# Final RMS norm overlapped with the last expert, with the last expert's rows merged and stored separately

A Trainium2 kernel in raw Bass, reviewed for correctness before it was run.

## The reference

~~~python
import math
import jax, jax.numpy as jnp
from jax import lax
import numpy as np
D_MODEL = 1024
BATCH = 1
SEQ = 128
DEPTH = 1
DEC_BATCH = 1
DEC_SEQ = 1024
PAST_LEN = 128
GRID_W = 64
D_MIX = D_MODEL
D_POOL = D_MIX // 2
D_LRU = D_MIX - D_POOL
D_IN = D_POOL + 2 * D_LRU
POOL_WINDOWS = (2, 4, 8, 16)
N_POOL_GROUPS = len(POOL_WINDOWS)
POOL_GROUP_W = D_POOL // N_POOL_GROUPS
N_LRU_HEADS = 8
LRU_HEAD_DIM = D_LRU // N_LRU_HEADS
CONV_W = 4
CONV_LEFT = CONV_W // 2
LRU_C = 8.0
N_EXPERTS = 16
EC_FACTOR = 2
D_EXPERT = 1024
N_MOD = 6
EPS = 1e-6
kernel_name = "hybrid_pool_rglru_ec_diffusion_step"
def _rmsnorm(x, g):
    xf = x.astype(jnp.float32)
    y = xf * lax.rsqrt(jnp.mean(xf * xf, axis=-1, keepdims=True) + EPS)
    return (y * g.astype(jnp.float32)).astype(x.dtype)
def _window_mean(u, w, axis):
    u0 = jnp.moveaxis(u, axis, 0)
    L = u0.shape[0]
    uf = u0.astype(jnp.float32)
    cs = jnp.concatenate([jnp.zeros_like(uf[:1]), jnp.cumsum(uf, axis=0)], axis=0)
    t = jnp.arange(L)
    lo = jnp.clip(t - w // 2, 0, L)
    hi = jnp.clip(t + (w - w // 2), 0, L)
    cnt = (hi - lo).astype(jnp.float32).reshape((L,) + (1,) * (u0.ndim - 1))
    m = (cs[hi] - cs[lo]) / cnt
    return jnp.moveaxis(m.astype(u.dtype), 0, axis)
def _pool_mixer(u, rows, w_pool, pool_scale):
    B, L, _ = u.shape
    ug = u.reshape(B, L, N_POOL_GROUPS, POOL_GROUP_W)
    outs = []
    for g, w in enumerate(POOL_WINDOWS):
        x_g = ug[:, :, g, :]
        if rows is None:
            m = _window_mean(x_g, w, 1)
        else:
            grid = x_g.reshape(B, rows, GRID_W, POOL_GROUP_W)
            m = _window_mean(_window_mean(grid, w, 2), w, 1).reshape(B, L, POOL_GROUP_W)
        outs.append(m - x_g)
    d = jnp.stack(outs, axis=2)
    y = jnp.einsum('blgc,gcd->blgd', d, w_pool).reshape(B, L, D_POOL)
    return y * pool_scale
def _conv_centred(x, w_conv, b_conv):
    L = x.shape[1]
    xp = jnp.pad(x, ((0, 0), (CONV_LEFT, CONV_W - 1 - CONV_LEFT), (0, 0)))
    y = b_conv
    for k in range(CONV_W):
        y = y + w_conv[k] * xp[:, k:k + L, :]
    return y
def _lin_combine(e1, e2):
    a1, b1 = e1
    a2, b2 = e2
    return a1 * a2, a2 * b1 + b2
def _rglru(xc, w_a, b_a, w_x, b_x, lam, h0, reverse):
    B, L, C = xc.shape
    xh = xc.reshape(B, L, N_LRU_HEADS, LRU_HEAD_DIM)
    r = jax.nn.sigmoid(jnp.einsum('blhi,hij->blhj', xh, w_a) + b_a).reshape(B, L, C)
    i = jax.nn.sigmoid(jnp.einsum('blhi,hij->blhj', xh, w_x) + b_x).reshape(B, L, C)
    log_a = -LRU_C * r.astype(jnp.float32) * jax.nn.softplus(-lam.astype(jnp.float32))
    a = jnp.exp(log_a)
    mult = jnp.sqrt(jnp.maximum(-jnp.expm1(2.0 * log_a), 0.0))
    b = mult * (i * xc).astype(jnp.float32)
    A, Bc = lax.associative_scan(_lin_combine, (a, b), axis=1, reverse=reverse)
    return A * h0.astype(jnp.float32)[:, None, :] + Bc
def _ec_moe(h, w_router, w_exp_gate, w_exp_up, w_exp_down):
    B, L, D = h.shape
    N = B * L
    flat = h.reshape(N, D)
    aff = jax.nn.softmax(jnp.einsum('nd,de->ne', flat, w_router).astype(jnp.float32), axis=-1)
    cap = EC_FACTOR * N // N_EXPERTS
    g, idx = lax.top_k(aff.T, cap)
    xs = flat[idx]
    hid = jax.nn.silu(jnp.einsum('ecd,edf->ecf', xs, w_exp_gate)) * jnp.einsum('ecd,edf->ecf', xs, w_exp_up)
    out = jnp.einsum('ecf,efd->ecd', hid, w_exp_down) * g[..., None].astype(h.dtype)
    y = jnp.zeros((N, D), h.dtype).at[idx.reshape(-1)].add(out.reshape(-1, D))
    return y.reshape(B, L, D)
def _layer(x, mod, h0, rows, p, want_state):
    shift1, scale1, gate1, shift2, scale2, gate2 = jnp.split(mod, N_MOD, axis=-1)
    hn = _rmsnorm(x, p['g_norm_mix']) * (1 + scale1) + shift1
    proj = jnp.einsum('bld,dk->blk', hn, p['w_in'])
    u_pool = proj[..., :D_POOL]
    u_lru = proj[..., D_POOL:D_POOL + D_LRU]
    u_gate = proj[..., D_POOL + D_LRU:]
    y_pool = _pool_mixer(u_pool, rows, p['w_pool'], p['pool_scale'])
    xc = _conv_centred(u_lru, p['w_conv'], p['b_conv'])
    hf = _rglru(xc, p['w_gate_a'][0], p['b_gate_a'][0], p['w_gate_x'][0], p['b_gate_x'][0], p['lru_lambda'][0], h0[:, 0], False)
    hb = _rglru(xc, p['w_gate_a'][1], p['b_gate_a'][1], p['w_gate_x'][1], p['b_gate_x'][1], p['lru_lambda'][1], h0[:, 1], True)
    y_lru = jax.nn.gelu(u_gate) * (hf + hb).astype(x.dtype)
    mix = jnp.einsum('blk,kd->bld', jnp.concatenate([y_pool, y_lru], axis=-1), p['w_out'])
    x = x + gate1 * mix
    hn2 = _rmsnorm(x, p['g_norm_ffn']) * (1 + scale2) + shift2
    x = x + gate2 * _ec_moe(hn2, p['w_router'], p['w_exp_gate'], p['w_exp_up'], p['w_exp_down'])
    if want_state:
        st = jnp.stack([hf[:, -1], hb[:, 0]], axis=1).astype(x.dtype)
        return x, st
    return x, None
def setup_inputs(seed: int = 0) -> dict:
    key = jax.random.key(seed)
    ks = jax.random.split(key, 32)
    f32 = jnp.float32
    nrm = lambda k, shape, s: jax.random.normal(k, shape, f32) * s
    u = jax.random.uniform(ks[20], (DEPTH, 2, D_LRU), f32, 0.9, 0.999)
    sig = u ** (1.0 / LRU_C)
    lam = jnp.log(sig) - jnp.log1p(-sig)
    return {
        'x_prompt': nrm(ks[0], (BATCH, SEQ, D_MODEL), 1.0),
        'x_sample': nrm(ks[1], (DEC_BATCH, DEC_SEQ, D_MODEL), 1.0),
        'state_rglru': nrm(ks[2], (DEC_BATCH, DEPTH, 2, D_LRU), 0.5),
        'c': nrm(ks[3], (DEC_BATCH, D_MODEL), 1.0),
        'c_ctx': nrm(ks[4], (D_MODEL,), 1.0),
        'w_mod': nrm(ks[5], (DEPTH, D_MODEL, N_MOD * D_MODEL), 0.5 * D_MODEL ** -0.5),
        'b_mod': nrm(ks[6], (DEPTH, N_MOD * D_MODEL), 0.01),
        'g_norm_mix': 1.0 + nrm(ks[7], (DEPTH, D_MODEL), 0.02),
        'g_norm_ffn': 1.0 + nrm(ks[8], (DEPTH, D_MODEL), 0.02),
        'w_in': nrm(ks[9], (DEPTH, D_MODEL, D_IN), D_MODEL ** -0.5),
        'w_pool': nrm(ks[10], (DEPTH, N_POOL_GROUPS, POOL_GROUP_W, POOL_GROUP_W), POOL_GROUP_W ** -0.5),
        'pool_scale': 0.5 + nrm(ks[11], (DEPTH, D_POOL), 0.1),
        'w_conv': nrm(ks[12], (DEPTH, CONV_W, D_LRU), CONV_W ** -0.5),
        'b_conv': nrm(ks[13], (DEPTH, D_LRU), 0.01),
        'w_gate_a': nrm(ks[14], (DEPTH, 2, N_LRU_HEADS, LRU_HEAD_DIM, LRU_HEAD_DIM), LRU_HEAD_DIM ** -0.5),
        'b_gate_a': nrm(ks[15], (DEPTH, 2, N_LRU_HEADS, LRU_HEAD_DIM), 0.01),
        'w_gate_x': nrm(ks[16], (DEPTH, 2, N_LRU_HEADS, LRU_HEAD_DIM, LRU_HEAD_DIM), LRU_HEAD_DIM ** -0.5),
        'b_gate_x': nrm(ks[17], (DEPTH, 2, N_LRU_HEADS, LRU_HEAD_DIM), 0.01),
        'lru_lambda': lam,
        'w_out': nrm(ks[18], (DEPTH, D_MIX, D_MODEL), D_MIX ** -0.5),
        'w_router': nrm(ks[19], (DEPTH, D_MODEL, N_EXPERTS), D_MODEL ** -0.5),
        'w_exp_gate': nrm(ks[21], (DEPTH, N_EXPERTS, D_MODEL, D_EXPERT), D_MODEL ** -0.5),
        'w_exp_up': nrm(ks[22], (DEPTH, N_EXPERTS, D_MODEL, D_EXPERT), D_MODEL ** -0.5),
        'w_exp_down': nrm(ks[23], (DEPTH, N_EXPERTS, D_EXPERT, D_MODEL), D_EXPERT ** -0.5),
        'g_final': 1.0 + nrm(ks[24], (D_MODEL,), 0.02),
    }
def reference(x_prompt, x_sample, state_rglru, c, c_ctx, w_mod, b_mod, g_norm_mix, g_norm_ffn, w_in, w_pool, pool_scale, w_conv, b_conv, w_gate_a, b_gate_a, w_gate_x, b_gate_x, lru_lambda, w_out, w_router, w_exp_gate, w_exp_up, w_exp_down, g_final):
    B = x_prompt.shape[0]
    rows = x_sample.shape[1] // GRID_W
    h0_ctx = jnp.zeros((B, 2, D_LRU), x_prompt.dtype)
    xp = x_prompt
    xs = x_sample
    states = []
    for l in range(DEPTH):
        p = {
            'g_norm_mix': g_norm_mix[l], 'g_norm_ffn': g_norm_ffn[l], 'w_in': w_in[l],
            'w_pool': w_pool[l], 'pool_scale': pool_scale[l], 'w_conv': w_conv[l], 'b_conv': b_conv[l],
            'w_gate_a': w_gate_a[l], 'b_gate_a': b_gate_a[l], 'w_gate_x': w_gate_x[l], 'b_gate_x': b_gate_x[l],
            'lru_lambda': lru_lambda[l], 'w_out': w_out[l], 'w_router': w_router[l],
            'w_exp_gate': w_exp_gate[l], 'w_exp_up': w_exp_up[l], 'w_exp_down': w_exp_down[l],
        }
        mod_ctx = (jnp.einsum('d,dk->k', jax.nn.silu(c_ctx), w_mod[l]) + b_mod[l])[None, None, :]
        mod_lat = (jnp.einsum('bd,dk->bk', jax.nn.silu(c), w_mod[l]) + b_mod[l])[:, None, :]
        xp, st = _layer(xp, mod_ctx, h0_ctx, None, p, True)
        xs, _ = _layer(xs, mod_lat, state_rglru[:, l], rows, p, False)
        states.append(st)
    y_prompt = _rmsnorm(xp, g_final)
    y_sample = _rmsnorm(xs, g_final)
    new_state_rglru = jnp.stack(states, axis=1)
    return (y_prompt, y_sample, new_state_rglru)
_drawn_inputs = setup_inputs
def setup_inputs(seed=0):
    import zlib
    import numpy as np
    out = dict(_drawn_inputs(seed))
    spreads = {}
    factors = {'state_rglru': 2.879,
     'g_norm_mix': 5.114,
     'g_norm_ffn': 8.0,
     'pool_scale': 2.851,
     'b_gate_a': 8.0,
     'b_gate_x': 8.0,
     'g_final': 2.857}
    for name, (base, spread) in spreads.items():
        noise = np.random.default_rng([zlib.crc32(name.encode()), seed]).standard_normal(out[name].shape)
        drawn = base * np.exp(spread * noise) if base else spread * noise
        out[name] = __import__('jax').numpy.asarray(drawn.astype(out[name].dtype))
    for name, factor in factors.items():
        out[name] = (out[name] * factor).astype(out[name].dtype)
    return out
~~~

## The kernel before

This version passed the check below.

Parts that the change does not touch are left out, as marked.

~~~python
from contextlib import ExitStack
import numpy as np
import concourse.bass as bass
from concourse import mybir
D = 1024
P = 128
KC = D // P
N_LAT, N_CTX = 1024, 128
T = N_LAT + N_CTX
NT = T // P
CTX_TILE = NT - 1
SEG = T // 3
GRID_W, GRID_H = 64, N_LAT // 64
PAD = 8
PW = GRID_W + 2 * PAD
PH = GRID_H + 2 * PAD
NG = 4
LC = 4
CONV_W = 4
NE, CAP_L, CAP_C = 16, 128, 16
CAP = CAP_L + CAP_C
EPS = 1e-6
UW = 256
UN = KC * UW
RAW = 6
TILES_A = 5
SPLIT = 4
UPE = 12
ROWS = {}
# ... lines 30 to 37 left out
def hybrid_step_kernel(nc, x_prompt, x_sample, state_rglru, c, c_ctx, w_mod, b_mod, g_norm_mix, g_norm_ffn,
# ... lines 39 to 42 left out
    ACT = mybir.ActivationFunctionType
    ALU = mybir.AluOpType
    AX = mybir.AxisListType
# ... lines 46 to 53 left out
    JOB = {j: n for n, j in enumerate(j for j in order if j[0] != "M")}
    NJOBS = len(JOB)
    POOL_ORDER = (3, 2, 1, 0)
    IN_CHUNK = {"P": 0, "L": 4, "E": 8}
# ... lines 58 to 66 left out
    UNIT = {u: n for n, u in enumerate(units)}
    OUT0 = UNIT[("out", 0)]
    MOE0 = len(units)
    def slot(n):
        return n % RAW
    def loads(n):
        return 16 * (n // RAW + 1)
    h_rows = nc.dram_tensor("h_rows", [T, D], f32).ap()
    y_rows = nc.dram_tensor("y_rows", [T, D], f32).ap()
    ctx = ExitStack()
    phase1, phase2, moe, last = ExitStack(), ExitStack(), ExitStack(), ExitStack()
    def sb(name, shape, dt=f32, stack=ctx):
        return stack.enter_context(nc.sbuf_tensor(name, shape, dt))
    def sem(name):
        return ctx.enter_context(nc.semaphore(name))
    with ctx:
        ps = ctx.enter_context(nc.psum_tensor("ps", [P, 8, 512], f32))
        raw = sb("raw", [P, RAW, KC, UW])
        ident = sb("ident", [P, P])
        ones = sb("ones", [P, P])
        vecs = sb("vecs", [P, P])
        states = sb("states", [P, 8])
        silu_c = sb("silu_c", [P, KC, 2])
        mod = sb("mod", [P, 48, 2])
        scale_a = sb("scale_a", [P, KC, 2])
        spare = sb("spare", [P, 2])
        half = sb("half", [P, 1])
        lam_t = sb("lam_t", [P, 6, 8])
        rate = sb("rate", [P, 2, 8])
        st_out, st_rows = sb("st_out", [P, 8]), sb("st_rows", [8, P])
        sumsq = sb("sumsq", [P, 3, NT])
        rstd = sb("rstd", [P, 3, NT])
        w_r = sb("w_r", [P, KC, NE])
        logit_max = sb("logit_max", [P, NT])
        prob_sum = sb("prob_sum", [P, NT])
        prob_inv = sb("prob_inv", [P, NT])
        probs = sb("probs", [P, NT, NE])
        g_lat, i_lat = sb("g_lat", [CAP_L, NE]), sb("i_lat", [CAP_L, NE], u32)
        g_ctx, i_ctx = sb("g_ctx", [CAP_C, NE]), sb("i_ctx", [CAP_C, NE], u32)
        gi_lat, gi_ctx = sb("gi_lat", [CAP_L, 1], u32), sb("gi_ctx", [CAP_C, 1], u32)
        si_lat, si_ctx = sb("si_lat", [CAP_L, 1], u32), sb("si_ctx", [CAP_C, 1], u32)
        sg_lat, sg_ctx = sb("sg_lat", [CAP_L, 1]), sb("sg_ctx", [CAP_C, 1])
        y_t = sb("y_t", [P, KC, T], stack=phase1)
        h_t = sb("h_t", [P, KC, T], stack=phase1)
        h_flat = h_t[:, :, :].rearrange("p k t -> p (k t)")
        bc = h_flat[:, 0:6 * D].rearrange("p (v s d) -> p v s d", v=3, s=2)
        g2 = h_flat[:, 7 * D:9 * D].rearrange("p (s d) -> p s d", s=2)
        x_in_stack = ExitStack()
        x_in = sb("x_in", [P, NT, D], stack=x_in_stack)
        junk0 = sb("junk0", [P, D], stack=x_in_stack)
# ... lines 117 to 122 left out
        UL, UC = 2, N_LAT + 5
# ... lines 124 to 132 left out
        NI = GRID_W + GRID_H + N_CTX
# ... lines 134 to 159 left out
        xt = sb("xt", [P, KC, 2, CAP], f32r, stack=moe)
        gate_f = sb("gate_f", [P, 2, 2, CAP], stack=moe)
        gate_s = sb("gate_s", [P, 2, 2, CAP], stack=moe)
        up_f = sb("up_f", [P, 2, CAP], stack=moe)
        hid_f = sb("hid_f", [P, 2, 2, CAP], stack=moe)
        hid = sb("hid", [P, KC, 2, CAP], f32r, stack=moe)
        down = sb("down", [P, KC, CAP], stack=moe)
        o_l = sb("o_l", [CAP_L, D], stack=moe)
        o_c = sb("o_c", [CAP_C, D], stack=moe)
        moe.close()
        y_end = sb("y_end", [P, NT, D], stack=last)
        junk2 = sb("junk2", [P, D], stack=last)
        g_fin = sb("g_fin", [P, D], stack=last)
        last.close()
        loaded = [sem(f"unit_loaded_{i}") for i in range(RAW)]
        rows_loaded, ident_loaded = sem("rows_loaded"), sem("ident_loaded")
        x_loaded = [sem(f"x_loaded_{t}") for t in range(NT)]
        small_loaded = sem("small_loaded")
        res_loaded = [sem(f"res_loaded_{i}") for i in range(2)]
        ones_ready = sem("ones_ready")
        vecs_turned, vecs_ready, silu_ready = sem("vecs_turned"), sem("vecs_ready"), sem("silu_ready")
        mods_done, mod1_ready, mod2_ready = sem("mods_done"), sem("mod1_ready"), sem("mod2_ready")
        mod_rows_ready, mod1_turned, part_ready = sem("mod_rows_ready"), sem("mod1_turned"), sem("part_ready")
# ... lines 183 to 199 left out
        gi_ready, gathered, x_turned, xt_hi, xt_lo = (sem("gather_index_ready"), sem("gathered"), sem("x_turned"),
                                                      sem("xt_hi"), sem("xt_lo"))
        hi_done, lo_done, unit_done = sem("hi_done"), sem("lo_done"), sem("unit_done")
        psum_read, silu_done, mul_done = sem("psum_read"), sem("silu_done"), sem("mul_done")
        hid_hi, hid_lo = sem("hid_hi"), sem("hid_lo")
        rows_turned, out_scaled, scattered = sem("rows_turned"), sem("out_scaled"), sem("scattered")
        si_ready, ctx_scaled = sem("scatter_index_ready"), sem("ctx_scaled")
        paused = sem("paused")
        y_loaded = [sem(f"y_loaded_{t}") for t in range(NT)]
        g_fin_loaded = sem("g_fin_loaded")
        sq3_ready, rstd3_ready, end_ready, stored = sem("sq3_ready"), sem("rstd3_ready"), sem("end_ready"), sem("stored")
        SMALL = 16 * 11
        LAG = 3
        def vec(name):
            a, b = ROWS[name]
            return vecs[:, a:b]
        def stream(t):
            return 1 if t == CTX_TILE else 0
        def unit_source(kind, u):
            w = {"mod": w_mod, "in": w_in, "out": w_out}[kind]
            return w[0, :, u * UW:(u + 1) * UW].rearrange("(k p) n -> p k n", p=P)
        def x_tile(t):
            return x_prompt[0, :, :] if t == CTX_TILE else x_sample[0, t * P:(t + 1) * P, :]
        def out_tile(t):
            return y_prompt[0, :, :] if t == CTX_TILE else y_sample[0, t * P:(t + 1) * P, :]
        TILES = list(range(NT - 1)) + [CTX_TILE]
        sources = {"b_mod": b_mod[0], "g_mix": g_norm_mix[0], "g_ffn": g_norm_ffn[0], "c": c[0], "c_ctx": c_ctx,
                   "pool_scale": pool_scale[0], "w_conv": w_conv[0].rearrange("k n -> (k n)"), "b_conv": b_conv[0],
                   "b_gate_a": b_gate_a[0].rearrange("r h i -> (r h i)"),
                   "b_gate_x": b_gate_x[0].rearrange("r h i -> (r h i)"),
                   "lam": lru_lambda[0].rearrange("r n -> (r n)")}
        EARLY_ROWS = ("c", "c_ctx", "g_mix", "g_ffn", "pool_scale")
        block = ctx.enter_context(nc.Block())
        @block.sync
        def _(sp):
            def wait_used(n):
                kind, u = units[n]
                if kind == "mod" and u < NMOD1:
                    sp.wait_ge(mods_done, u + 1)
                elif kind == "mod":
                    sp.wait_ge(part_ready, u - NMOD1 + 1)
                elif kind == "in":
                    sp.wait_ge(job_done, 1 + max(JOB[(x, k)] for x, a in IN_CHUNK.items() for k in range(4)
                                                 if (a + k) // 2 == u))
                else:
                    sp.wait_ge(mix_done, NT)
            def load_unit(n):
                kind, u = units[n]
                if n >= RAW:
                    wait_used(n - RAW)
                sp.dma_start(raw[:, slot(n), :, :], unit_source(kind, u)).then_inc(loaded[slot(n)], 16)
            for name, (a, b) in ROWS.items():
                if name not in EARLY_ROWS:
                    sp.dma_start(rows_in[a:b, :], sources[name].rearrange("(r n) -> r n", n=P)).then_inc(rows_loaded, 16)
            for n in range(MOE0):
                load_unit(n)
            def load_residual(s):
                if s >= 2:
                    sp.wait_ge(x1_ready, s - 1)
                else:
                    sp.wait_ge(scan_done, 2 * LC)
                    sp.wait_ge(job_read, NJOBS)
                    sp.wait_ge(gelu_used, LC)
                    sp.wait_ge(pooled, NG)
                sp.dma_start(x_res[:, s % 2, :], x_tile(TILES[s])).then_inc(res_loaded[s % 2], 16)
            EXPERTS = {"g": w_exp_gate, "u": w_exp_up, "d": w_exp_down}
            def load_expert(e, j):
# ... lines 267 to 270 left out
                sp.dma_start(raw[:, slot(MOE0 + j), :, :], src.rearrange("o (k p) n -> p (o k) n", p=P))\
                  .then_inc(loaded[slot(MOE0 + j)], 16)
            free = [j for j in range(RAW) if MOE0 + j - RAW < OUT0]
            load_residual(0)
            load_residual(1)
            for j in free:
                wait_used(MOE0 + j - RAW)
                load_expert(0, j)
            for s in range(2, NT):
                load_residual(s)
            for j in range(len(free), UPE):
                if j < RAW:
                    wait_used(MOE0 + j - RAW)
                else:
                    sp.wait_ge(lo_done, j - RAW + 1)
                load_expert(0, j)
            with sp.Fori(1, NE) as e:
                for j in range(UPE):
                    sp.wait_ge(lo_done, e * UPE + (j - RAW + 1))
                    load_expert(e, j)
            sp.wait_ge(scattered, 32 * NE)
            sp.wait_ge(unit_done, UPE * NE)
            sp.dma_start(g_fin[:, :], g_final.partition_broadcast(P)).then_inc(g_fin_loaded, 16)
            for t in range(NT):
                sp.dma_start(y_end[:, t, :], y_rows[t * P:(t + 1) * P, :]).then_inc(y_loaded[t], 16)
            for t in range(NT):
                sp.wait_ge(end_ready, t + 1)
                sp.dma_start(out_tile(t), y_end[:, t, :]).then_inc(stored, 16)
            sp.wait_ge(stored, 16 * NT)
            sp.wait_ge(state_stored, 16)
        @block.scalar
        def _(act):
            steps = [0]
            def link(ins):
                ins.then_inc(act_step, 1)
                steps[0] += 1
                act.wait_ge(act_step, steps[0])
            act.dma_start(ident[:, :], identity).then_inc(ident_loaded, 16)
            for name in EARLY_ROWS:
# ... lines 310 to 318 left out
            for t in range(NT):
                act.wait_ge(x_loaded[t], 16)
                act.activation(junk0[:, :], x_in[:, t, :], ACT.Square, accum_out=sumsq[:, 0, t:t + 1]).then_inc(sq_ready, 1)
                act.wait_ge(sq_ready, t + 1)
            link(act.activation(lam_t[:, 0, :], vec("lam"), ACT.Abs))
# ... lines 324 to 329 left out
            for job in order:
# ... lines 331 to 342 left out
                elif kind == "L":
# ... lines 344 to 351 left out
                    act.activation(up[:, UL + 2 * SEG:UL + N_LAT], ps[:, b + 2, 0:N_LAT - 2 * SEG], ACT.Copy)
                    act.activation(up[:, UC:UC + N_CTX], ps[:, b + 2, N_LAT - 2 * SEG:SEG], ACT.Copy).then_inc(job_read, 1)
                elif kind == "P":
                    q = POOL_ORDER.index(k)
# ... lines 356 to 407 left out
            for s in range(NT + 1):
# ... lines 409 to 412 left out
                if 0 <= s - 1 < NT:
                    t = s - 1
                    act.wait_ge(max_ready, t + 1)
                    act.activation(probs[:, t, :], ps[:, 6, 0:NE], ACT.Exp, bias=logit_max[:, t:t + 1],
                                   accum_out=prob_sum[:, t:t + 1]).then_inc(exp_ready, 1)
                if s < NT:
                    act.wait_ge(rstd2_ready, s + 1)
# ... lines 420 to 431 left out
            def split_high(e, j):
                m = e * UPE + j
                load_base = e * (16 * UPE // RAW)
                act.wait_ge(loaded[slot(MOE0 + j)], load_base + loads(MOE0 + j))
                if not (isinstance(e, int) and e == 0 and j < SPLIT):
                    act.wait_ge(unit_done, m + (1 - SPLIT))
                act.activation(split[:, j % SPLIT, 0, :, :], raw[:, slot(MOE0 + j), :, :], ACT.Copy).then_inc(hi_done, 1)
            def hidden_high(e, k):
                act.wait_ge(mul_done, e * 4 + (k + 1))
                if not (isinstance(e, int) and e == 0):
                    act.wait_ge(unit_done, e * UPE)
                act.activation(hid[:, 2 * k:2 * k + 2, 0, :], hid_f[:, k % 2, :, :], ACT.Copy).then_inc(hid_hi, 1)
            def after_product(e, j):
                if j < 8 and j % 2 == 0:
                    k = j // 2
                    act.wait_ge(psum_read, e * UPE + (j + 1))
                    if not (isinstance(e, int) and e == 0 and k < 2):
                        act.wait_ge(mul_done, e * 4 + (k - 1))
# ... lines 450 to 454 left out
            def input_high(e):
                act.wait_ge(x_turned, e + 1)
                for h in range(2):
                    act.activation(xt[:, 4 * h:4 * h + 4, 0, 0:CAP_L], ps[:, 6 + h, :].rearrange("p (k n) -> p k n", k=4),
                                   ACT.Copy)
                act.activation(xt[:, :, 0, CAP_L:CAP], ps[:, 0, 0:KC * CAP_C].rearrange("p (k n) -> p k n", k=KC),
                               ACT.Copy).then_inc(xt_hi, 1)
            def expert(e, is_first, is_last):
                for j in range(UPE):
                    if not (is_first and j < LAG):
                        split_high(e, j)
                    if j >= LAG:
                        after_product(e, j - LAG)
                    if j == 7 + LAG and not is_last:
                        input_high(e + 1)
            act.wait_ge(hn2_ready, NT)
            act.wait_ge(mix_done, NT)
            for j in range(LAG):
                split_high(0, j)
            input_high(0)
            expert(0, True, False)
            with act.Fori(1, NE - 1) as e:
                expert(e, False, False)
            expert(NE - 1, False, True)
            for t in range(NT):
                act.wait_ge(y_loaded[t], 16)
                act.activation(junk2[:, :], y_end[:, t, :], ACT.Square, accum_out=sumsq[:, 2, t:t + 1]).then_inc(sq3_ready, 1)
                act.wait_ge(sq3_ready, t + 1)
        @block.gpsimd
        def _(pool):
            steps = [0]
            def link(ins):
                ins.then_inc(pool_step, 1)
                steps[0] += 1
                pool.wait_ge(pool_step, steps[0])
            pool.memset(half[:, :], -0.5).then_inc(half_ready, 1)
            link(pool.memset(spare[:, :], 0.0))
            pool.wait_ge(half_ready, 1)
            def root(norm, t, ready, done):
                pool.wait_ge(ready, t + 1)
                link(pool.tensor_scalar(rstd[:, norm, t:t + 1], sumsq[:, norm, t:t + 1], 1.0 / D, EPS, ALU.mult, ALU.add))
                pool.tensor_tensor(rstd[:, norm, t:t + 1], rstd[:, norm, t:t + 1], half[:, :], ALU.pow).then_inc(done, 1)
            for t in range(NT):
                root(0, t, sq_ready, rstd_ready)
            pool.wait_ge(job_done, KC)
            pool.memset(w_gates[:, :, :, :, :], 0.0).then_inc(pool_step, 1)
            pool.memset(pad_l[:, :, :, :], 0.0).then_inc(pool_step, 1)
            pool.memset(pad_c[:, :, :], 0.0).then_inc(pool_step, 1)
            pool.memset(tall[:, :, :], 0.0).then_inc(pool_step, 1)
            steps[0] += 4
            pool.wait_ge(pool_step, steps[0])
# ... lines 506 to 546 left out
            for s in range(NT):
                t = TILES[s]
                pool.wait_ge(x1_ready, s + 1)
                pool.dma_start(y_rows[t * P:(t + 1) * P, :], x1[:, s % 2, :]).then_inc(y_stored[s % 2], 16)
                root(1, s, sq2_ready, rstd2_ready)
                pool.wait_ge(hn2_ready, s + 1)
                pool.dma_start(h_rows[t * P:(t + 1) * P, :], hn2[:, s % 2, :]).then_inc(h_stored[s % 2], 16)
            pool.wait_ge(h_stored[0], 16 * ((NT + 1) // 2))
            pool.wait_ge(h_stored[1], 16 * (NT // 2))
            pool.wait_ge(y_stored[0], 16 * ((NT + 1) // 2))
            pool.wait_ge(y_stored[1], 16 * (NT // 2))
            pool.wait_ge(routed, 4)
            def pause(before):
                if not (isinstance(before, int) and before == 0):
                    pool.wait_ge(paused, before)
                pool.tensor_tensor(spare[:, 1:2], spare[:, 0:1], spare[:, 0:1], ALU.add).then_inc(paused, 1)
            def gather(e, paused_before):
                if not (isinstance(e, int) and e == 0):
                    pool.wait_ge(x_turned, e)
                pool.wait_ge(gi_ready, e + 1)
                pause(paused_before)
                pool.indirect_dma_start(x_l[:, :], None, h_rows, bass.IndirectOffsetOnAxis(ap=gi_lat[:, :], axis=0))\
                    .then_inc(gathered, 16)
                pool.indirect_dma_start(x_c[:, :], None, h_rows, bass.IndirectOffsetOnAxis(ap=gi_ctx[:, :], axis=0))\
                    .then_inc(gathered, 16)
            def scatter(e, paused_before):
                pool.wait_ge(out_scaled, e + 1)
                pause(paused_before)
                pool.indirect_dma_start(y_rows, bass.IndirectOffsetOnAxis(ap=si_lat[:, :], axis=0), o_l[:, :], None,
                                        compute_op=ALU.add).then_inc(scattered, 16)
                pool.indirect_dma_start(y_rows, bass.IndirectOffsetOnAxis(ap=si_ctx[:, :], axis=0), o_c[:, :], None,
                                        compute_op=ALU.add).then_inc(scattered, 16)
                pool.wait_ge(scattered, e * 32 + 32)
            gather(0, 0)
            gather(1, 1)
            with pool.Fori(1, NE - 1) as e:
                scatter(e - 1, 2 * e)
                gather(e + 1, 2 * e + 1)
            scatter(NE - 2, 2 * NE - 2)
            scatter(NE - 1, 2 * NE - 1)
            for t in range(NT):
                root(2, t, sq3_ready, rstd3_ready)
        @block.vector
        def _(dve):
            steps = [0]
            def link(ins):
                ins.then_inc(dve_step, 1)
                steps[0] += 1
                dve.wait_ge(dve_step, steps[0])
            dve.memset(ones[:, :], 1.0).then_inc(ones_ready, 1)
            dve.wait_ge(vecs_turned, 2)
            dve.tensor_copy(vecs[:, :], ps[:, 7, 0:P]).then_inc(vecs_ready, 1)
            dve.tensor_copy(states[:, :], ps[:, 7, P:P + 8]).then_inc(vecs_ready, 1)
            dve.wait_ge(vecs_ready, 2)
            for t in range(NT):
                dve.wait_ge(rstd_ready, t + 1)
                dve.tensor_scalar(x_in[:, t, :], x_in[:, t, :], rstd[:, 0, t:t + 1], None, ALU.mult).then_inc(xn_ready, 1)
            dve.wait_ge(lam_act, 1)
            dve.tensor_scalar(lam_t[:, 2, :], lam_t[:, 1, :], 1.0, None, ALU.add).then_inc(lam_dve, 1)
            dve.wait_ge(lam_dve, 1)
            link(dve.tensor_scalar(lam_t[:, 4, :], lam_t[:, 2, :], -1.0, None, ALU.add))
# ... lines 608 to 616 left out
            link(dve.tensor_scalar(rate[:, 0, :], lam_t[:, 0, :], 4.0, None, ALU.mult))
            dve.tensor_scalar(rate[:, 1, :], lam_t[:, 0, :], -8.0, None, ALU.mult).then_inc(rate_ready, 1)
            def add_bias(a, b):
                v = vecs[:, a:b].unsqueeze(2).broadcast_to([P, b - a, 2])
# ... lines 621 to 631 left out
            SEQS = ((UL, 0, N_LAT), (UC, N_LAT, N_CTX))
# ... lines 633 to 651 left out
            def scan(k, r):
# ... lines 653 to 668 left out
                if r == 1:
                    dve.tensor_tensor(y_t[:, LC + k, :], y_t[:, LC + k, :], tau[:, :], ALU.add).then_inc(scan_done, 1)
                    dve.wait_ge(scan_done, d + 1)
                else:
# ... lines 673 to 687 left out
            def gated(k):
                dve.wait_ge(job_read, JOB[("E", k)] + 1)
                dve.tensor_tensor(y_t[:, LC + k, :], y_t[:, LC + k, :], gelu[:, 0:T], ALU.mult).then_inc(gelu_used, 1)
            def modulate(u):
                n = UNIT[("mod", NMOD1 + u)]
                dve.wait_ge(loaded[slot(n)], loads(n))
                if u >= 2:
                    dve.wait_ge(mods_done, NMOD1 + u - 1)
# ... lines 696 to 776 left out
            FIRST = CAP_L // 8
# ... lines 778 to 797 left out
            for s in range(NT + 1):
                if s < NT:
# ... lines 800 to 806 left out
                    dve.tensor_tensor(x1[:, s % 2, :], ps[:, b:b + 2, :].rearrange("p b n -> p (b n)"),
                                      bc[:, 0, stream(t), :], ALU.mult).then_inc(mix_read, 1)
                    dve.wait_ge(mix_read, s + 1)
                    dve.tensor_tensor(x1[:, s % 2, :], x1[:, s % 2, :], x_res[:, s % 2, :], ALU.add).then_inc(x1_ready, 1)
                if s >= 1:
                    softmax_max(s - 1)
# ... lines 813 to 832 left out
            link(dve.tensor_copy(rev_bf[:, :], top_bi[:, ::-1]))
            dve.tensor_scalar(rev_bf[:, :], rev_bf[:, :], float(TILES_A * P), None, ALU.add).then_inc(top_ready, 1)
            link(dve.tensor_copy(top_cf[:, :], top_ci[:, :]))
            dve.tensor_scalar(top_cf[:, :], top_cf[:, :], float(N_LAT), None, ALU.add).then_inc(top_ready, 1)
            dve.wait_ge(top_turned, 6)
            link(dve.tensor_copy(pair[:, :, :], ps[:, 4, 0:4 * NE].rearrange("p (n e) -> p n e", n=4)))
            dve.tensor_tensor(g_lat[:, :], pair[:, 0, :], pair[:, 2, :], ALU.max).then_inc(routed, 1)
            dve.tensor_tensor(pair_d[:, 0, :], pair[:, 0, :], pair[:, 2, :], ALU.is_ge).then_inc(dve_step, 1)
            dve.tensor_tensor(pair_d[:, 1, :], pair[:, 1, :], pair[:, 3, :], ALU.subtract).then_inc(dve_step, 1)
            steps[0] += 2
            dve.wait_ge(dve_step, steps[0])
            link(dve.tensor_tensor(pair_d[:, 0, :], pair_d[:, 0, :], pair_d[:, 1, :], ALU.mult))
            link(dve.tensor_tensor(pair_d[:, 0, :], pair_d[:, 0, :], pair[:, 3, :], ALU.add))
            dve.tensor_copy(i_lat[:, :], pair_d[:, 0, :]).then_inc(routed, 1)
            dve.tensor_copy(g_ctx[:, :], ps[0:CAP_C, 5, 0:NE]).then_inc(routed, 1)
            dve.tensor_copy(i_ctx[:, :], ps[0:CAP_C, 5, NE:2 * NE]).then_inc(routed, 1)
            dve.wait_ge(routed, 4)
            def column(x, e):
                return x[:, e:e + 1] if isinstance(e, int) else x[:, bass.ds(e, 1)]
            def gather_index(e):
                dve.wait_ge(routed, 4)
                dve.tensor_copy(gi_lat[:, :], column(i_lat, e))
                dve.tensor_copy(gi_ctx[:, :], column(i_ctx, e)).then_inc(gi_ready, 1)
            def split_low(e, j):
                dve.wait_ge(hi_done, e * UPE + (j + 1))
                dve.tensor_tensor(split[:, j % SPLIT, 1, :, :], raw[:, slot(MOE0 + j), :, :],
                                  split[:, j % SPLIT, 0, :, :].bitcast(f32), ALU.subtract).then_inc(lo_done, 1)
            def hidden_low(e, k):
                dve.wait_ge(hid_hi, e * 4 + (k + 1))
                dve.tensor_tensor(hid[:, 2 * k:2 * k + 2, 1, :], hid_f[:, k % 2, :, :],
                                  hid[:, 2 * k:2 * k + 2, 0, :].bitcast(f32), ALU.subtract).then_inc(hid_lo, 1)
            def after_product(e, j):
                if j < 8 and j % 2 and not (isinstance(e, int) and e == 0 and j == 1):
                    dve.wait_ge(mul_done, e * 4 + j // 2)
                dve.wait_ge(unit_done, e * UPE + (j + 1))
                k = j // 2 if j < 8 else j - 8
                dst = down[:, 2 * k:2 * k + 2, :] if j >= 8 else up_f[:, :, :] if j % 2 else gate_f[:, k % 2, :, :]
# ... lines 870 to 872 left out
                if j < 8 and j % 2:
                    if k > 0:
                        hidden_low(e, k - 1)
                    dve.wait_ge(silu_done, e * 4 + (k + 1))
                    dve.wait_ge(psum_read, e * UPE + (j + 1))
                    dve.tensor_tensor(hid_f[:, k % 2, :, :], up_f[:, :, :], gate_s[:, k % 2, :, :], ALU.mult)\
                       .then_inc(mul_done, 1)
                    if k == 3:
                        hidden_low(e, 3)
            def input_low(e):
                dve.wait_ge(xt_hi, e + 1)
                for h in range(2):
                    dve.tensor_tensor(xt[:, 4 * h:4 * h + 4, 1, 0:CAP_L], ps[:, 6 + h, :].rearrange("p (k n) -> p k n", k=4),
                                      xt[:, 4 * h:4 * h + 4, 0, 0:CAP_L].bitcast(f32), ALU.subtract)
                dve.tensor_tensor(xt[:, :, 1, CAP_L:CAP], ps[:, 0, 0:KC * CAP_C].rearrange("p (k n) -> p k n", k=KC),
                                  xt[:, :, 0, CAP_L:CAP].bitcast(f32), ALU.subtract).then_inc(xt_lo, 1)
            def scatter_index(e):
                dve.wait_ge(routed, 4)
                dve.tensor_copy(si_lat[:, :], column(i_lat, e))
                dve.tensor_copy(si_ctx[:, :], column(i_ctx, e))
                dve.tensor_copy(sg_lat[:, :], column(g_lat, e))
                dve.tensor_copy(sg_ctx[:, :], column(g_ctx, e)).then_inc(si_ready, 1)
            def scale_rows(e):
                dve.wait_ge(si_ready, e + 1)
                dve.wait_ge(rows_turned, e + 1)
                for h in range(2):
                    a, b = 512 * h, 512 * h + 512
# ... lines 900 to 902 left out
                for h in range(2):
                    a, b = 512 * h, 512 * h + 512
                    ins = dve.scalar_tensor_tensor(out=o_l[:, a:b], in0=ps[:, 6 + h, :], scalar=sg_lat[:, 0:1],
                                                   in1=g2[:, 0, a:b], op0=ALU.mult, op1=ALU.mult)
                ins.then_inc(out_scaled, 1)
            def expert(e, is_first, is_last):
                for j in range(UPE):
                    if j == 1 and not is_last:
# ... lines 911 to 913 left out
                    if j == UPE - 1 and not is_first:
                        dve.wait_ge(scattered, e * 32)
                    if j >= LAG:
                        after_product(e, j - LAG)
                    elif not is_first:
                        after_product(e - 1, j - LAG + UPE)
                    if not (is_first and j < LAG):
                        split_low(e, j)
                    if j == LAG and not is_first:
                        scale_rows(e - 1)
                    if j == 7 + LAG and not is_last:
                        input_low(e + 1)
            gather_index(0)
            for j in range(LAG):
                split_low(0, j)
            input_low(0)
            expert(0, True, False)
            with dve.Fori(1, NE - 1) as e:
                expert(e, False, False)
            expert(NE - 1, False, True)
            for j in range(UPE - LAG, UPE):
                after_product(NE - 1, j)
            scatter_index(NE - 1)
            scale_rows(NE - 1)
            dve.wait_ge(g_fin_loaded, 16)
            for t in range(NT):
                dve.wait_ge(rstd3_ready, t + 1)
                dve.scalar_tensor_tensor(out=y_end[:, t, :], in0=y_end[:, t, :], scalar=rstd[:, 2, t:t + 1],
                                         in1=g_fin[:, :], op0=ALU.mult, op1=ALU.mult).then_inc(end_ready, 1)
        @block.tensor
        def _(pe):
            pe.wait_ge(ident_loaded, 16)
            pe.wait_ge(rows_loaded, 16 * (len(ROWS) + 1))
            pe.transpose(ps[:, 7, 0:P], rows_in[:, :], ident[:, :]).then_inc(vecs_turned, 1)
            pe.transpose(ps[:, 7, P:P + 8], rows_st[:, :], ident[0:8, 0:8]).then_inc(vecs_turned, 1)
            pe.wait_ge(silu_ready, 1)
            for u in range(NMOD1):
                n = UNIT[("mod", u)]
                pe.wait_ge(loaded[slot(n)], loads(n))
                for k in range(KC):
                    ins = pe.matmul(ps[0:2, u // 2, (u % 2) * UW:(u % 2 + 1) * UW], silu_c[:, k, :], raw[:, slot(n), k, :],
# ... lines 955 to 968 left out
            for job in order:
# ... lines 970 to 988 left out
                elif kind in IN_CHUNK:
                    ch = IN_CHUNK[kind] + k
                    n = UNIT[("in", ch // 2)]
                    if job == ("L", 0):
                        pe.wait_ge(job_read, KC)
                    pe.wait_ge(loaded[slot(n)], loads(n))
                    for kk in range(KC):
                        for seg in range(3):
# ... lines 997 to 1028 left out
            for u in range(D // UW):
                pe.wait_ge(loaded[slot(OUT0 + u)], loads(OUT0 + u))
            def out_product(s, u):
                t = TILES[s]
# ... lines 1033 to 1073 left out
            for n, best in enumerate((top_c, top_cf)):
                pe.transpose(ps[0:CAP_C, 5, n * NE:(n + 1) * NE], best[:, :], ident[0:NE, 0:NE]).then_inc(top_turned, 1)
            def turn_input(e):
                pe.wait_ge(gathered, e * 32 + 32)
                if not (isinstance(e, int) and e == 0):
                    pe.wait_ge(psum_read, e * UPE - 5)
                    if not (isinstance(e, int) and e == 1):
                        pe.wait_ge(out_scaled, e - 1)
                for k in range(KC):
                    pe.transpose(ps[:, 6 + k // 4, (k % 4) * P:(k % 4 + 1) * P], x_l[:, k * P:(k + 1) * P], ident[:, :])
                for k in range(KC):
                    ins = pe.transpose(ps[:, 0, k * CAP_C:(k + 1) * CAP_C], x_c[:, k * P:(k + 1) * P],
                                       ident[0:CAP_C, 0:CAP_C])
                ins.then_inc(x_turned, 1)
            def turn_rows(e):
                pe.wait_ge(psum_read, e * UPE + UPE)
                if isinstance(e, int) and e == NE - 1:
                    pe.wait_ge(out_scaled, e)
                else:
                    pe.wait_ge(xt_lo, e + 2)
# ... lines 1094 to 1098 left out
                ins.then_inc(rows_turned, 1)
            def product(e, j, is_last):
                pe.wait_ge(lo_done, e * UPE + (j + 1))
                some = not (isinstance(e, int) and e == 0)
                if some or j >= 3:
                    pe.wait_ge(psum_read, e * UPE + (j - 2))
                if j == 0:
                    pe.wait_ge(xt_lo, e + 1)
# ... lines 1107 to 1113 left out
                for i in range(2):
                    out = ps[:, 2 * (j % 3) + i, :]
                    for c in range(KC):
# ... lines 1117 to 1120 left out
                        ins = pe.matmul(out[:, 0:CAP], split[:, j % SPLIT, 1, c, i * P:(i + 1) * P], src[:, c, 0, :],
                                        start=False, stop=(c == KC - 1))
                ins.then_inc(unit_done, 1)
            def expert(e, is_first, is_last):
                for j in range(UPE):
                    product(e, j, is_last)
                    if j == 0 and not is_first:
                        turn_rows(e - 1)
                    if j == 7 and not is_last:
                        turn_input(e + 1)
            pe.wait_ge(routed, 4)
            turn_input(0)
            expert(0, True, False)
            with pe.Fori(1, NE - 1) as e:
                expert(e, False, False)
            expert(NE - 1, False, True)
            turn_rows(NE - 1)
_INS = ["x_prompt", "x_sample", "state_rglru", "c", "c_ctx", "w_mod", "b_mod", "g_norm_mix", "g_norm_ffn", "w_in",
        "w_pool", "pool_scale", "w_conv", "b_conv", "w_gate_a", "b_gate_a", "w_gate_x", "b_gate_x", "lru_lambda",
        "w_out", "w_router", "w_exp_gate", "w_exp_up", "w_exp_down", "g_final"]
_OUTS = [((1, N_CTX, D), "float32"), ((1, N_LAT, D), "float32"), ((1, 1, 2, LC * P), "float32")]
# ... lines 1142 to 1151 left out
def kernel(**inputs):
# ... lines 1153 to 1158 left out
    for name in _INS + list(consts):
        a = np.ascontiguousarray(inputs[name] if name in inputs else consts[name])
        arrays[f"in_{name}_dram"] = a
        args.append(nc.dram_tensor(f"in_{name}_dram", a.shape, _mybir.dt.from_np(a.dtype), kind="ExternalInput").ap())
    for i, (shape, dtype) in enumerate(_OUTS):
        args.append(nc.dram_tensor(f"out_{i}_dram", shape, _mybir.dt.from_np(np.dtype(dtype)),
# ... lines 1165 to 1169 left out
~~~

## The change

The final norm used to start only after the sixteenth expert's rows had been scattered into `y_rows`. Now, once experts 0 to 14 have been added, all nine row tiles are loaded into freed `raw` slots, normalised and stored while the last expert is still computing. The rows chosen by the last expert are gathered back into `x_l` and `x_c`, added to `o_l` and `o_c`, and normalised on their own. They are then written by index over the stored outputs, which removes the last accumulate-scatter and the serial tail.

~~~diff
--- before.py
+++ after.py
@@ -73,9 +73,9 @@
         return 16 * (n // RAW + 1)
     h_rows = nc.dram_tensor("h_rows", [T, D], f32).ap()
     y_rows = nc.dram_tensor("y_rows", [T, D], f32).ap()
     ctx = ExitStack()
-    phase1, phase2, moe, last = ExitStack(), ExitStack(), ExitStack(), ExitStack()
+    phase1, phase2, moe = ExitStack(), ExitStack(), ExitStack()
     def sb(name, shape, dt=f32, stack=ctx):
         return stack.enter_context(nc.sbuf_tensor(name, shape, dt))
     def sem(name):
         return ctx.enter_context(nc.semaphore(name))
@@ -93,17 +93,18 @@
         half = sb("half", [P, 1])
         lam_t = sb("lam_t", [P, 6, 8])
         rate = sb("rate", [P, 2, 8])
         st_out, st_rows = sb("st_out", [P, 8]), sb("st_rows", [8, P])
-        sumsq = sb("sumsq", [P, 3, NT])
-        rstd = sb("rstd", [P, 3, NT])
+        sumsq = sb("sumsq", [P, 4, NT])
+        rstd = sb("rstd", [P, 4, NT])
         w_r = sb("w_r", [P, KC, NE])
         logit_max = sb("logit_max", [P, NT])
         prob_sum = sb("prob_sum", [P, NT])
         prob_inv = sb("prob_inv", [P, NT])
         probs = sb("probs", [P, NT, NE])
         g_lat, i_lat = sb("g_lat", [CAP_L, NE]), sb("i_lat", [CAP_L, NE], u32)
         g_ctx, i_ctx = sb("g_ctx", [CAP_C, NE]), sb("i_ctx", [CAP_C, NE], u32)
+        last_ctx = sb("last_ctx", [CAP_C, 1], u32)
         gi_lat, gi_ctx = sb("gi_lat", [CAP_L, 1], u32), sb("gi_ctx", [CAP_C, 1], u32)
         si_lat, si_ctx = sb("si_lat", [CAP_L, 1], u32), sb("si_ctx", [CAP_C, 1], u32)
         sg_lat, sg_ctx = sb("sg_lat", [CAP_L, 1]), sb("sg_ctx", [CAP_C, 1])
         y_t = sb("y_t", [P, KC, T], stack=phase1)
@@ -165,13 +166,11 @@
         hid = sb("hid", [P, KC, 2, CAP], f32r, stack=moe)
         down = sb("down", [P, KC, CAP], stack=moe)
         o_l = sb("o_l", [CAP_L, D], stack=moe)
         o_c = sb("o_c", [CAP_C, D], stack=moe)
+        junk2 = sb("junk2", [P, D], stack=moe)
+        g_fin = sb("g_fin", [P, D], stack=moe)
         moe.close()
-        y_end = sb("y_end", [P, NT, D], stack=last)
-        junk2 = sb("junk2", [P, D], stack=last)
-        g_fin = sb("g_fin", [P, D], stack=last)
-        last.close()
         loaded = [sem(f"unit_loaded_{i}") for i in range(RAW)]
         rows_loaded, ident_loaded = sem("rows_loaded"), sem("ident_loaded")
         x_loaded = [sem(f"x_loaded_{t}") for t in range(NT)]
         small_loaded = sem("small_loaded")
@@ -206,10 +205,14 @@
         si_ready, ctx_scaled = sem("scatter_index_ready"), sem("ctx_scaled")
         paused = sem("paused")
         y_loaded = [sem(f"y_loaded_{t}") for t in range(NT)]
         g_fin_loaded = sem("g_fin_loaded")
+        rows_back, sum_ready = sem("rows_back"), sem("sum_ready")
+        sq4_ready, rstd4_ready, last_ready, last_stored = (sem("sq4_ready"), sem("rstd4_ready"), sem("last_ready"),
+                                                           sem("last_stored"))
         sq3_ready, rstd3_ready, end_ready, stored = sem("sq3_ready"), sem("rstd3_ready"), sem("end_ready"), sem("stored")
         SMALL = 16 * 11
+        END_STEP = 8
         LAG = 3
         def vec(name):
             a, b = ROWS[name]
             return vecs[:, a:b]
@@ -219,8 +222,11 @@
             w = {"mod": w_mod, "in": w_in, "out": w_out}[kind]
             return w[0, :, u * UW:(u + 1) * UW].rearrange("(k p) n -> p k n", p=P)
         def x_tile(t):
             return x_prompt[0, :, :] if t == CTX_TILE else x_sample[0, t * P:(t + 1) * P, :]
+        def y_end(t):
+            a = t % 2 * (KC // 2)
+            return raw[:, slot(MOE0 + (UPE - RAW) + t // 2), a:a + KC // 2, :].rearrange("p k n -> p (k n)")
         def out_tile(t):
             return y_prompt[0, :, :] if t == CTX_TILE else y_sample[0, t * P:(t + 1) * P, :]
         TILES = list(range(NT - 1)) + [CTX_TILE]
         sources = {"b_mod": b_mod[0], "g_mix": g_norm_mix[0], "g_ffn": g_norm_ffn[0], "c": c[0], "c_ctx": c_ctx,
@@ -287,17 +293,20 @@
             with sp.Fori(1, NE) as e:
                 for j in range(UPE):
                     sp.wait_ge(lo_done, e * UPE + (j - RAW + 1))
                     load_expert(e, j)
-            sp.wait_ge(scattered, 32 * NE)
-            sp.wait_ge(unit_done, UPE * NE)
             sp.dma_start(g_fin[:, :], g_final.partition_broadcast(P)).then_inc(g_fin_loaded, 16)
-            for t in range(NT):
-                sp.dma_start(y_end[:, t, :], y_rows[t * P:(t + 1) * P, :]).then_inc(y_loaded[t], 16)
-            for t in range(NT):
-                sp.wait_ge(end_ready, t + 1)
-                sp.dma_start(out_tile(t), y_end[:, t, :]).then_inc(stored, 16)
+            sp.wait_ge(scattered, 32 * (NE - 1))
+            for t in range(NT + 2):
+                if t < NT:
+                    if t % 2 == 0:
+                        sp.wait_ge(lo_done, (NE - 1) * UPE + (UPE - RAW) + t // 2 + 1)
+                    sp.dma_start(y_end(t), y_rows[t * P:(t + 1) * P, :]).then_inc(y_loaded[t], 16)
+                if t >= 2:
+                    sp.wait_ge(end_ready, t - 1)
+                    sp.dma_start(out_tile(t - 2), y_end(t - 2)).then_inc(stored, 16)
             sp.wait_ge(stored, 16 * NT)
+            sp.wait_ge(last_stored, 32)
             sp.wait_ge(state_stored, 16)
         @block.scalar
         def _(act):
             steps = [0]
@@ -466,8 +475,15 @@
                     if j >= LAG:
                         after_product(e, j - LAG)
                     if j == 7 + LAG and not is_last:
                         input_high(e + 1)
+                    if is_last and j >= END_STEP:
+                        last_norm(j - END_STEP)
+            def last_norm(t):
+                act.wait_ge(y_loaded[t], 16)
+                if t > 0:
+                    act.wait_ge(sq3_ready, t)
+                act.activation(junk2[:, :], y_end(t), ACT.Square, accum_out=sumsq[:, 2, t:t + 1]).then_inc(sq3_ready, 1)
             act.wait_ge(hn2_ready, NT)
             act.wait_ge(mix_done, NT)
             for j in range(LAG):
                 split_high(0, j)
@@ -475,12 +491,16 @@
             expert(0, True, False)
             with act.Fori(1, NE - 1) as e:
                 expert(e, False, False)
             expert(NE - 1, False, True)
-            for t in range(NT):
-                act.wait_ge(y_loaded[t], 16)
-                act.activation(junk2[:, :], y_end[:, t, :], ACT.Square, accum_out=sumsq[:, 2, t:t + 1]).then_inc(sq3_ready, 1)
-                act.wait_ge(sq3_ready, t + 1)
+            for t in range(UPE - END_STEP, NT):
+                last_norm(t)
+            act.wait_ge(sq3_ready, NT)
+            act.wait_ge(sum_ready, 1)
+            act.activation(junk2[:, :], x_l[:, :], ACT.Square, accum_out=sumsq[:, 3, 0:1]).then_inc(sq4_ready, 1)
+            act.wait_ge(sum_ready, 2)
+            act.wait_ge(sq4_ready, 1)
+            act.activation(junk2[0:CAP_C, :], x_c[:, :], ACT.Square, accum_out=sumsq[0:CAP_C, 3, 1:2]).then_inc(sq4_ready, 1)
         @block.gpsimd
         def _(pool):
             steps = [0]
             def link(ins):
@@ -489,12 +509,13 @@
                 pool.wait_ge(pool_step, steps[0])
             pool.memset(half[:, :], -0.5).then_inc(half_ready, 1)
             link(pool.memset(spare[:, :], 0.0))
             pool.wait_ge(half_ready, 1)
-            def root(norm, t, ready, done):
+            def root(norm, t, ready, done, n=P):
                 pool.wait_ge(ready, t + 1)
-                link(pool.tensor_scalar(rstd[:, norm, t:t + 1], sumsq[:, norm, t:t + 1], 1.0 / D, EPS, ALU.mult, ALU.add))
-                pool.tensor_tensor(rstd[:, norm, t:t + 1], rstd[:, norm, t:t + 1], half[:, :], ALU.pow).then_inc(done, 1)
+                x = rstd[0:n, norm, t:t + 1]
+                link(pool.tensor_scalar(x, sumsq[0:n, norm, t:t + 1], 1.0 / D, EPS, ALU.mult, ALU.add))
+                pool.tensor_tensor(x, x, half[0:n, :], ALU.pow).then_inc(done, 1)
             for t in range(NT):
                 root(0, t, sq_ready, rstd_ready)
             pool.wait_ge(job_done, KC)
             pool.memset(w_gates[:, :, :, :, :], 0.0).then_inc(pool_step, 1)
@@ -554,9 +575,9 @@
             pool.wait_ge(h_stored[0], 16 * ((NT + 1) // 2))
             pool.wait_ge(h_stored[1], 16 * (NT // 2))
             pool.wait_ge(y_stored[0], 16 * ((NT + 1) // 2))
             pool.wait_ge(y_stored[1], 16 * (NT // 2))
-            pool.wait_ge(routed, 4)
+            pool.wait_ge(routed, 5)
             def pause(before):
                 if not (isinstance(before, int) and before == 0):
                     pool.wait_ge(paused, before)
                 pool.tensor_tensor(spare[:, 1:2], spare[:, 0:1], spare[:, 0:1], ALU.add).then_inc(paused, 1)
@@ -582,11 +603,27 @@
             with pool.Fori(1, NE - 1) as e:
                 scatter(e - 1, 2 * e)
                 gather(e + 1, 2 * e + 1)
             scatter(NE - 2, 2 * NE - 2)
-            scatter(NE - 1, 2 * NE - 1)
+            pool.wait_ge(x_turned, NE)
+            pause(2 * NE - 1)
+            pool.indirect_dma_start(x_l[:, :], None, y_rows, bass.IndirectOffsetOnAxis(ap=gi_lat[:, :], axis=0))\
+                .then_inc(rows_back, 16)
+            pool.indirect_dma_start(x_c[:, :], None, y_rows, bass.IndirectOffsetOnAxis(ap=gi_ctx[:, :], axis=0))\
+                .then_inc(rows_back, 16)
             for t in range(NT):
                 root(2, t, sq3_ready, rstd3_ready)
+            root(3, 0, sq4_ready, rstd4_ready)
+            root(3, 1, sq4_ready, rstd4_ready, CAP_C)
+            pool.wait_ge(stored, 16 * NT)
+            pool.wait_ge(last_ready, 1)
+            pause(2 * NE)
+            pool.indirect_dma_start(y_sample[0], bass.IndirectOffsetOnAxis(ap=gi_lat[:, :], axis=0), x_l[:, :], None)\
+                .then_inc(last_stored, 16)
+            pool.wait_ge(last_ready, 2)
+            pause(2 * NE + 1)
+            pool.indirect_dma_start(y_prompt[0], bass.IndirectOffsetOnAxis(ap=last_ctx[:, :], axis=0), x_c[:, :], None)\
+                .then_inc(last_stored, 16)
         @block.vector
         def _(dve):
             steps = [0]
             def link(ins):
@@ -845,13 +882,15 @@
             link(dve.tensor_tensor(pair_d[:, 0, :], pair_d[:, 0, :], pair[:, 3, :], ALU.add))
             dve.tensor_copy(i_lat[:, :], pair_d[:, 0, :]).then_inc(routed, 1)
             dve.tensor_copy(g_ctx[:, :], ps[0:CAP_C, 5, 0:NE]).then_inc(routed, 1)
             dve.tensor_copy(i_ctx[:, :], ps[0:CAP_C, 5, NE:2 * NE]).then_inc(routed, 1)
-            dve.wait_ge(routed, 4)
+            dve.tensor_scalar(last_ctx[:, :], ps[0:CAP_C, 5, 2 * NE - 1:2 * NE], -float(N_LAT), None, ALU.add)\
+               .then_inc(routed, 1)
+            dve.wait_ge(routed, 5)
             def column(x, e):
                 return x[:, e:e + 1] if isinstance(e, int) else x[:, bass.ds(e, 1)]
             def gather_index(e):
-                dve.wait_ge(routed, 4)
+                dve.wait_ge(routed, 5)
                 dve.tensor_copy(gi_lat[:, :], column(i_lat, e))
                 dve.tensor_copy(gi_ctx[:, :], column(i_ctx, e)).then_inc(gi_ready, 1)
             def split_low(e, j):
                 dve.wait_ge(hi_done, e * UPE + (j + 1))
@@ -886,9 +925,9 @@
                                       xt[:, 4 * h:4 * h + 4, 0, 0:CAP_L].bitcast(f32), ALU.subtract)
                 dve.tensor_tensor(xt[:, :, 1, CAP_L:CAP], ps[:, 0, 0:KC * CAP_C].rearrange("p (k n) -> p k n", k=KC),
                                   xt[:, :, 0, CAP_L:CAP].bitcast(f32), ALU.subtract).then_inc(xt_lo, 1)
             def scatter_index(e):
-                dve.wait_ge(routed, 4)
+                dve.wait_ge(routed, 5)
                 dve.tensor_copy(si_lat[:, :], column(i_lat, e))
                 dve.tensor_copy(si_ctx[:, :], column(i_ctx, e))
                 dve.tensor_copy(sg_lat[:, :], column(g_lat, e))
                 dve.tensor_copy(sg_ctx[:, :], column(g_ctx, e)).then_inc(si_ready, 1)
@@ -922,25 +961,43 @@
                     if j == LAG and not is_first:
                         scale_rows(e - 1)
                     if j == 7 + LAG and not is_last:
                         input_low(e + 1)
+                    if is_last and j >= END_STEP + 1:
+                        last_norm(j - END_STEP - 1)
+            def last_norm(t):
+                dve.wait_ge(g_fin_loaded, 16)
+                dve.wait_ge(rstd3_ready, t + 1)
+                dve.scalar_tensor_tensor(out=y_end(t), in0=y_end(t), scalar=rstd[:, 2, t:t + 1], in1=g_fin[:, :],
+                                         op0=ALU.mult, op1=ALU.mult).then_inc(end_ready, 1)
             gather_index(0)
             for j in range(LAG):
                 split_low(0, j)
             input_low(0)
             expert(0, True, False)
             with dve.Fori(1, NE - 1) as e:
                 expert(e, False, False)
             expert(NE - 1, False, True)
+            done = UPE - END_STEP - 1
             for j in range(UPE - LAG, UPE):
+                for _ in range(2):
+                    if done < NT:
+                        last_norm(done)
+                        done += 1
                 after_product(NE - 1, j)
             scatter_index(NE - 1)
             scale_rows(NE - 1)
-            dve.wait_ge(g_fin_loaded, 16)
-            for t in range(NT):
-                dve.wait_ge(rstd3_ready, t + 1)
-                dve.scalar_tensor_tensor(out=y_end[:, t, :], in0=y_end[:, t, :], scalar=rstd[:, 2, t:t + 1],
-                                         in1=g_fin[:, :], op0=ALU.mult, op1=ALU.mult).then_inc(end_ready, 1)
+            dve.wait_ge(rows_back, 32)
+            dve.wait_ge(out_scaled, NE)
+            dve.tensor_tensor(x_l[:, :], x_l[:, :], o_l[:, :], ALU.add).then_inc(sum_ready, 1)
+            dve.tensor_tensor(x_c[:, :], x_c[:, :], o_c[:, :], ALU.add).then_inc(sum_ready, 1)
+            dve.wait_ge(sum_ready, 2)
+            dve.wait_ge(rstd4_ready, 1)
+            dve.scalar_tensor_tensor(out=x_l[:, :], in0=x_l[:, :], scalar=rstd[:, 3, 0:1], in1=g_fin[:, :],
+                                     op0=ALU.mult, op1=ALU.mult).then_inc(last_ready, 1)
+            dve.wait_ge(rstd4_ready, 2)
+            dve.scalar_tensor_tensor(out=x_c[:, :], in0=x_c[:, :], scalar=rstd[0:CAP_C, 3, 1:2], in1=g_fin[0:CAP_C, :],
+                                     op0=ALU.mult, op1=ALU.mult).then_inc(last_ready, 1)
         @block.tensor
         def _(pe):
             pe.wait_ge(ident_loaded, 16)
             pe.wait_ge(rows_loaded, 16 * (len(ROWS) + 1))
@@ -1127,9 +1184,9 @@
                     if j == 0 and not is_first:
                         turn_rows(e - 1)
                     if j == 7 and not is_last:
                         turn_input(e + 1)
-            pe.wait_ge(routed, 4)
+            pe.wait_ge(routed, 5)
             turn_input(0)
             expert(0, True, False)
             with pe.Fori(1, NE - 1) as e:
                 expert(e, False, False)
~~~

## The check

The check is the build for the chip, then a run in the instruction-level simulator with its race detector on. The run must end, and the outputs must be finite and agree with the reference within bounds. The ways it can end:

A. it passes
B. a data race: two accesses to the same memory (SBUF, PSUM or DRAM) that nothing orders, a PSUM bank conflict among them
C. a semaphore race: a wait that different increments can meet, or an increment or clear that is not ordered with a wait and can change what the wait sees
D. deadlock or hang: instructions wait on each other for ever, whether the build finds the cycle, the simulator stops, or the run times out
E. NaN or inf turns up in an output or on the way
F. wrong values: finite, but they differ from the reference by more than the check allows
G. a read of memory that was never written or still holds another tile's data, or an access out of bounds
H. the build refuses the kernel: no space, an operand or instruction that the hardware rules do not allow, or a check of the builder such as low-precision accumulation
I. the chip stops the program with an error

## The review, before the run

**Raw slots as `y_end`.** `y_end(t)` lies in the slot of unit j = 6 + t//2 of expert 15, half t%2, and 4·256 = 1024 columns fit. SP waits `lo_done` ≥ 180 + 6 + t//2 + 1, which is exactly that unit's `split_low`. `split_low` itself waited on `hi_done`, so both readers of the slot have finished. PE reads `split`, not `raw`, in this phase. No expert load follows in these slots. Dropping the `unit_done` wait is sound because `y_end` no longer overlaps `split`.

**Deadlock, the riskiest area.**
- ACT step 8 `last_norm(0)` needs `y_loaded[0]`, hence `scattered` 480 and `lo_done` 187. These come from DVE `scale_rows(14)` at step 3 and `split_low` at step 6, neither of which depends on ACT step 8.
- DVE step 9 `last_norm(0)` needs Pool's `root(2,0)`. Pool issues the gather-back without waiting for it, so it gets there.
- ACT step 10 needs `y_loaded[2]`. SP issues load 2 before its first `end_ready` wait.
- ACT step 11 needs `y_loaded[3]`, hence `end_ready` 1 from DVE step 9.
- Load 4 needs `end_ready` 2 (DVE step 10) and `lo_done` 189. Load 5 needs `end_ready` 3 (DVE step 11).
- The tail runs tiles 3–4, 5–6 and 7–8 before `after_product` 9, 10 and 11 respectively. Load 8 needs `end_ready` 6, which is tile 5. All nine tiles are covered and no cycle appears.
- The `mul_done` / `hid_hi` handshake for k = 3 stays acyclic wherever the hidden ACT lines put `hidden_high(15,3)`, because `last_norm(2)` and DVE's `last_norm(0)` depend on nothing later.

**Counts.**
- `paused` is 30 after the loop and 31 after `scatter(14)`. The new calls wait 31, 32 and 33, which match.
- `scattered` now ends at 480. SP waits `32 * (NE - 1)` and DVE waits `e * 32` = 480 at e = 15.
- `rows_back` and `last_stored` are waited at their totals of 32, and `stored` at 144.
- `routed` has five increments, all from DVE, and every visible wait is 5.

**`x_l` / `x_c` reuse.** Pool waits `x_turned` ≥ 16 before gathering over them, so PE is done. The gather follows `scatter(14)`, whose own wait proves the additions landed. DVE waits `rows_back` 32 and `out_scaled` 16 before adding. As with the old scatter, `out_scaled` also covers the earlier `o_c` writes. ACT's square follows `sum_ready`. The in-place scaling follows `rstd4_ready`, which follows `sq4_ready`, so ACT's read is over. `o_l` is rewritten only after `scattered` 480.

**Indices.** `gi_lat` still holds expert 15, since no `gather_index` follows. Latent row numbers equal `y_sample` rows. `last_ctx` takes PSUM column 2·NE−1, expert 15's context index, minus 1024, giving 0..127. Indices within one expert are distinct. The bank 5 read precedes `routed` 5, which PE awaits.

**DRAM order.** Indexed writes wait `stored` ≥ 16·NT, so they land after the nine tile stores. SP waits `last_stored` before ending. The SP and Pool reads of `y_rows` overlap only as reads.

**Space and overlay.** `junk2` and `g_fin` add 8 KiB to `moe`. The visible sizes, with a 64 KiB `split` and 8 KiB kept for `g2`, come to about 180 KiB per partition, below the roughly 208 KiB usable figure on the Trainium skill's SBUF page. Both are first written during expert 15, after every engine has passed routing. `junk2` reuse within ACT is serialised by `sq3_ready` and `sq4_ready`.

**Numerics.** The formula is unchanged. Column 3 of `sumsq` and `rstd` is written before it is read, and the 16-row case slices `half` and `rstd` to 16 partitions.

**Least trusted place.** The indexed store to `y_sample[0]` and `y_prompt[0]`, views of three-dimensional output tensors, where earlier indirect targets were whole two-dimensional tensors. Offset 0 and row stride D should give the same addressing. The hidden allocation lines come second.

A 85%, B 4%, C 1%, D 3%, E 1%, F 2%, G 1%, H 3%, I 0%.
Forecast: A

## The result

The version passed the check.

## Which parts matter

Each of these was run through the same check:

- the change without its part at lines 493 to 589 (from `def root(norm, t, ready, done):`) of the kernel before: deadlocked ("DeadlockException: Deadlock detected! / simulate(): machine quiescent with 41 timeline(s) still parked — deadlock: /   core 0 I-1249: parked on SemWait { wait: SyncWait { sync_type: semaphore, id: 192, ant_name: Some("out_scaled"), wait_mode: sem_ge_imm, wait_value: Some(16), wait_reg: None }, receive_overhead_ns: 8 }")

## Why

The full change passed. One run with a part left out exists, and it shows what the Pool section carries. The rest below is read from printed lines.

**Pool's queue order.** The left-out part is the whole Pool edit, so Pool keeps `scatter(NE - 1, 2 * NE - 1)`. In its code order that call opens with `pool.wait_ge(out_scaled, e + 1)`, which is 16, and only then come the `root(2, t, ...)` calls.

In the DVE's code order, `last_norm(0)` runs at step 9 of the last expert and waits `rstd3_ready` ≥ 1. Only afterwards comes `scale_rows(NE - 1)`, which raises `out_scaled` to 16. So Pool waits for the DVE's later increment, and the DVE waits for Pool's later root.

The tool names `out_scaled` with wait value 16. The DVE's own wait for 16 stands behind that same `last_norm` and behind `rows_back`, so by code order the parked one is Pool's. The other parked timelines are not printed. That run could not have ended in any case, since without the Pool edit nothing raises `rows_back`, `rstd4_ready` or `last_stored`; the parked wait shows only where the first stop lies.

The full version removes the cycle. Pool waits `x_turned` ≥ 16, issues the gather-back and goes on to the roots with no wait on `out_scaled`.

**ACT against the loads.** ACT reaches `last_norm(0)` at step 8, after `split_high` of that step. The load of tile 0 needs `lo_done` ≥ 15·12 + 6 + 1 = 187, which is the last expert's `split_low` 6. It also needs `scattered` ≥ 480, which follows `scale_rows(14)` at DVE step 3. Both come before anything that waits on ACT's step 8.

With `END_STEP` at 5 instead of 8, ACT would wait for that load before issuing `split_high` 6, which `split_low` 6 needs. That would be a lock (not run).

**Reuse of raw slots.** `y_end(t)` takes the slot of unit 6 + t//2. The wait `(NE - 1) * UPE + (UPE - RAW) + t // 2 + 1` is that unit's `split_low`, and `split_low` follows `split_high` through `hi_done`. A count one lower would let the load overwrite weights still being split (not run).

**Gather-back and sum.** `scatter(NE - 2, ...)` ends with `pool.wait_ge(scattered, e * 32 + 32)`, which is 480, so `y_rows` holds experts 0 to 14 before it is read. The DVE adds only after `rows_back` 32 and `out_scaled` 16. Its wait on `sum_ready` 2 orders the in-place scaling after its own adds, and its waits on `rstd4_ready` order it after ACT's squares.

**Two writers of one output row.** The tile stores write every row, including stale values for rows that expert 15 chose. `pool.wait_ge(stored, 16 * NT)` puts the indexed stores after all nine. Without it, two DRAM writes would be unordered and the stale row could remain (not run). SP ends only after `last_stored` 32.

**Context indices.** `last_ctx` subtracts `N_LAT` from the last expert's column, because `y_prompt[0]` has 128 rows. Using `gi_ctx` there would address rows from 1024 upward (not run).

**Not settled.** No run isolates the `stored` wait, the `lo_done` count, the index shift or the fifth `routed` increment. That `gi_lat` still holds expert 15 rests partly on lines left out, with the passing values as support.

## On a chip

No chip run is shown. The Trainium skill's DMA page says a row index repeated within one indirect scatter keeps a single writer's data, so the last stores rest on the last expert's rows being distinct, which the check supports only for the inputs it used. The time gained by the overlap is not shown at all.

## The review in hindsight

The forecast was right. The deciding step was the deadlock trace, in particular "Pool issues the gather-back without waiting for it, so it gets there". The run without the Pool section fits this: with the old scatter still ahead of the roots, Pool by code order stops on `out_scaled` 16, the wait that the tool names. That run leaves out the gather-back and the indexed stores too, so it does not isolate the queue order.

The counts of `lo_done`, `scattered`, `paused` and `stored` agree with the printed lines. The place named as least trusted, the indexed store into views of the output tensors, gave no trouble in the simulator. The review gave the order of Pool's queue one short bullet, although the one run with a part left out deadlocked there. It did not spell out that an `out_scaled` wait ahead of the roots would close a cycle.

## What to carry to other kernels

When work is pulled forward on one engine, list what every helper engine's queue holds ahead of the step that now has to come sooner. A wait left in front of it that needs later work of the engine it serves, as Pool's `out_scaled` 16 ahead of the roots does here, turns an overlap into a deadlock. Edits to several engines that form one handshake have to be made together. Where a second store corrects rows of a first, make it wait for the first store's full completion count, since the Trainium skill's DMA page says the queue alone does not order them.
